# A change to a kernel

A Trainium2 kernel in raw Bass. Each change is traced through the code before it is run; then its result is given, and at the end why.

## The inputs

From the reference program:

~~~python
D_MODEL = 2048
BATCH = 1
SEQ = 256
DEPTH = 1
CHUNK = 64
MIX_WIDTH = D_MODEL
RWKV_WIDTH = MIX_WIDTH // 2
RWKV_HEAD = 64
RWKV_HEADS = RWKV_WIDTH // RWKV_HEAD
DECAY_LORA = max(32, int(round(1.8 * RWKV_WIDTH ** 0.5 / 32)) * 32)
ICL_LORA = max(32, int(round(1.8 * RWKV_WIDTH ** 0.5 / 32)) * 32)
GATE_LORA = max(32, int(round(0.6 * RWKV_WIDTH ** 0.8 / 32)) * 32)
DECAY_SCALE = math.exp(-0.5)
GN_EPS = 64e-5
SWA_WIDTH = MIX_WIDTH - RWKV_WIDTH
SWA_HEAD = 64
SWA_Q_HEADS = SWA_WIDTH // SWA_HEAD
SWA_KV_HEADS = 4
SWA_GROUP = SWA_Q_HEADS // SWA_KV_HEADS
WINDOW = 128
WINDOW_CHUNKS = WINDOW // CHUNK
ROPE_THETA = 500000.0
ROT_DIM = SWA_HEAD // 4
NEG_INF = -1e30
MEM_LEN = 256
X_HEADS = 4
X_HEAD = D_MODEL // X_HEADS
D_FF = int(round(8 * D_MODEL / 3 / 256)) * 256
CONV_WIDTH = 3
RMS_EPS = 1e-6
N_RWKV_IN = 3 * RWKV_WIDTH + DECAY_LORA + ICL_LORA + GATE_LORA
N_SWA_IN = (SWA_Q_HEADS + 2 * SWA_KV_HEADS) * SWA_HEAD
N_IN = N_RWKV_IN + N_SWA_IN
~~~

The reference program's inputs, by name, type and shape:

~~~text
x: float32 [1, 256, 2048]
mem: float32 [1, 256, 2048]
positions: int32 [1, 256]
norm_mix_pre: float32 [1, 2048]
norm_mix_post: float32 [1, 2048]
w_in: float32 [1, 2048, 4896]
shift_mu: float32 [1, 3360]
w0: float32 [1, 1024]
w_lora_up: float32 [1, 64, 1024]
a0: float32 [1, 1024]
a_lora_up: float32 [1, 64, 1024]
g_lora_up: float32 [1, 160, 1024]
k_k: float32 [1, 1024]
k_a: float32 [1, 1024]
r_k: float32 [1, 16, 64]
ln_x_w: float32 [1, 1024]
ln_x_b: float32 [1, 1024]
attn_sinks: float32 [1, 16]
w_out: float32 [1, 2048, 2048]
norm_cross_pre: float32 [1, 2048]
norm_cross_post: float32 [1, 2048]
mem_norm: float32 [2048]
wq_x: float32 [1, 2048, 2048]
wk_x: float32 [1, 2048, 2048]
wv_x: float32 [1, 2048, 2048]
wo_x: float32 [1, 2048, 2048]
norm_ffn_pre: float32 [1, 2048]
norm_ffn_post: float32 [1, 2048]
w_up: float32 [1, 2048, 10752]
conv_w: float32 [1, 3, 5376]
conv_b: float32 [1, 5376]
w_down: float32 [1, 5376, 2048]
~~~

## The kernel

This version passes the check below. Parts that the changes do not touch are left out, as marked.

~~~python
import math
import concourse.bass as bass
from concourse import mybir
from contextlib import ExitStack
F32, F32R, I32 = mybir.dt.float32, mybir.dt.float32r, mybir.dt.int32
ALU, ACT, AX = mybir.AluOpType, mybir.ActivationFunctionType, mybir.AxisListType
D, SEQ, MEM, P = 2048, 256, 256, 128
KT = D // P
TT = SEQ // P
CH = 64
NCH = SEQ // CH
RW, HD = 1024, 64
# ... lines 13 to 17 left out
XHEADS, XHD = 4, 512
DECAY_SCALE = math.exp(-0.5)
GN_EPS, RMS_EPS = 64e-5, 1e-6
# ... lines 21 to 23 left out
B_SWA, B_LORA, B_RKV, B_WK, B_WV, B_OUT, B_WQ, B_WO, B_UP, B_DOWN = 0, 3, 4, 10, 14, 18, 22, 26, 30, 51
N_UP, N_DOWN = 21, 4
# ... lines 26 to 31 stand in the diff
    return COLS if B_LORA <= g < B_WV or B_WQ <= g < B_WO or B_UP <= g < B_DOWN else ROWS
# ... lines 33 to 39 stand in the diff
    yield from [("rope",), H, H, H, ("swa_kT",), ("swa_qT", 0), H, H]
# ... lines 41 to 46 left out
def rwkv_steps():
    H = HERE
    yield from [("uv_zero", 0)]
    for G in range(4):
# ... lines 51 to 90 left out
def weave(steps, hus):
    hus = list(hus)
    out = [hus.pop(0) if s == HERE else s for s in steps]
    return out, hus
# ... lines 95 to 102 left out
    return out + hus[done:]
# ... lines 104 to 121 stand in the diff
            cross += spread(jobs, half_units(B_WQ + h + 1, B_WQ + h + 2))
# ... lines 123 to 129 stand in the diff
        for s in part:
# ... lines 131 to 137 left out
def build(nc, a, out):
    mix_steps, cross_steps, ffn_steps = schedule()
    ctx = ExitStack()
    with ctx:
        base = 16640
        def sb(name, shape, dt, at):
            return nc.alloc_sbuf_tensor_at(name, [P] + list(shape), dt, offset=base + at)
# ... lines 145 to 158 left out
        colA, colB, colC = const("colA", [P]), const("colB", [P]), const("colC", [P])
        ident, hones = const("ident", [P]), const("hones", [P])
# ... lines 161 to 166 left out
        ssq = const("ssq", [TT, 4])
        stat = const("stat", [8, TT])
        soft = const("soft", [6, 4])
        assert at[0] <= 106496, at
        R = 106496
        feat = sb("feat", [32, SEQ], F32, R)
        y_T = feat[:, 0:KT]
        junk = sb("junk", [D], F32, R + 16384)
        slot_at = [R + 32768 + 2048 * i for i in range(4)]
        lora = sb("lora", [3, SEQ], F32, R + 40960)
# ... lines 177 to 184 stand in the diff
        zq = sb("zq", [TT, 24, HD], F32, S + 16384)
# ... lines 186 to 189 left out
        rope = sb("rope", [4, 20, 8], F32, S + 40960)
# ... lines 191 to 197 left out
        decay, rate, kk, inv_norm, cum, exp_neg, k_new, y_grp, bonus0, bonus1 = (
            sb(name, [2, SEQ], F32, o) for name, o in zip(
                ("decay", "rate", "kk", "inv_norm", "cum", "exp_neg", "k_new", "y_grp", "bonus0", "bonus1"), slot_at))
        bonus = [bonus0, bonus1]
        y_sq, rstd, bonus_v, gate_g = decay, rate, kk, exp_neg
# ... lines 203 to 210 left out
        y_rows = sb("y_rows", [TT, D], F32, R + 16384)
        x_res = sb("x_res", [TT, D], F32, R + 32768)
        kx = sb("kx", [KT, MEM], F32, R + 49152)
        vx = sb("vx", [TT, 4, 512], F32, R + 65536)
        g_post = sb("g_post", [D], F32, R + 81920)
# ... lines 216 to 220 left out
        F = R + 86016
# ... lines 222 to 226 left out
        y_fin = sb("y_fin", [TT, D], F32, 65536)
        x_fin = sb("x_fin", [TT, D], F32, 81920)
        g_fin = sb("g_fin", [D], F32, F)
        acc = [ctx.enter_context(nc.psum_tensor(f"acc{i}", [P, 1024], F32)) for i in range(2)]
# ... lines 231 to 234 left out
        def S_(name):
            if name not in sems:
                sems[name] = ctx.enter_context(nc.semaphore(name))
            return sems[name]
        raw_loaded = [S_(f"raw_loaded{j}") for j in range(4)]
        rawd_loaded = [S_(f"rawd_loaded{j}") for j in range(RAW_D)]
        hi_ready, lo_ready, used = S_("hi_ready"), S_("lo_ready"), S_("used")
        evac_done = S_("evac_done")
# ... lines 243 to 254 left out
            eng.wait_ge(job_free[n % 2], n // 2 + 1)
# ... lines 256 to 261 stand in the diff
            return js[n % 2]
# ... lines 263 to 265 left out
            return 1 if c % 2 == 0 else 0
# ... lines 267 to 274 stand in the diff
                src[B_SWA + i] = (w_in, N_RWKV + 512 * i, 512)
# ... lines 276 to 295 left out
            with sp.Fori(0, N_UP) as b:
                for j in range(4):
                    sp.wait_ge(lo_ready, (b + B_UP) * HU + (2 * j + 2 - HU))
                    for part in range(2):
                        sp.dma_start(raw[:, j, :, part * 256:part * 256 + 256],
                                     a["w_up"][0, j * 512:(j + 1) * 512, bass.ds(b * 256 + part * DFF, 256)]
# ... lines 302 to 308 stand in the diff
                             a["w_down"][0, k * 256:(k + 1) * 256, bass.ds(b * 512, 512)]
# ... lines 310 to 312 left out
            with sp.Fori(1, N_DOWN) as b:
# ... lines 314 to 332 stand in the diff
            for name, c in (("w0", C_W0), ("a0", C_A0), ("k_k", C_KK), ("k_a", C_KA), ("ln_x_w", C_LNW), ("ln_x_b", C_LNB)):
                vec(name, 8, 0, c)
                n += 1
            pool.dma_start(pack[C_RK:C_RK + 8, 0, :], a["r_k"].rearrange("l (f h) d -> (l f) (h d)", h=2)).then_inc(S_("pack_loaded"), 16)
            pool.dma_start(pack[0:26, 1, :], a["shift_mu"][:, 0:26 * P].rearrange("l (f p) -> (l f) p", p=P)).then_inc(S_("pack_loaded"), 16)
            pool.dma_start(pack[26:27, 1, 0:32], a["shift_mu"][:, 26 * P:26 * P + 32]).then_inc(S_("pack_loaded"), 16)
            vec("conv_b", FT_FF, 1, CB_CB)
# ... lines 340 to 347 stand in the diff
                cnt[0] += 1
                ins.then_inc(marks, 1)
                pool.wait_ge(marks, cnt[0])
# ... lines 351 to 360 stand in the diff
            mark(nc.gpsimd.memset(lvl_t[:], 0.0))
# ... lines 362 to 383 left out
            nc.gpsimd.memset(reset[:].rearrange("p (c t) -> p c t", t=CH)[:, :, 0:1], 0.0).then_inc(S_("masks"), 1)
            produced(pool, "fill", 0, 2)
# ... lines 386 to 392 stand in the diff
                    produced(pool, "lora_wa", G - 1)
# ... lines 394 to 402 left out
            xv = a["x"].rearrange("b (t p) d -> p (b t) d", p=P)
            pool.dma_start(x_res[:], xv).then_inc(S_("xres_loaded"), 16)
            pool.dma_start(g_post[:], a["norm_mix_post"][0].partition_broadcast(P)).then_inc(S_("gpost_loaded"), 16)
# ... lines 406 to 414 stand in the diff
            pool.dma_start(x_fin[:], out.rearrange("b (t p) d -> p (b t) d", p=P)).then_inc(S_("x2_loaded"), 16)
            pool.wait_ge(S_("actl_ready"), N_UP)
            pool.dma_start(g_fin[:], a["norm_ffn_post"][0].partition_broadcast(P)).then_inc(S_("gpost_loaded"), 16)
        @block.scalar
        def _(act):
            A = nc.scalar.activation
            def w_high(q, g, k, n=512, up=False):
                j = k // 2
                if up:
                    act.wait_ge(raw_loaded[j], g * 32 + (32 - 16 * B_UP))
                else:
                    act.wait_ge(raw_loaded[j], g * 16 + 16)
                if not (isinstance(q, int) and q < SLOTS):
                    act.wait_ge(used, q + (1 - SLOTS))
                A(w_hi[:, k % SLOTS, :, 0:n], raw[:, j, 2 * (k % 2):2 * (k % 2) + 2, 0:n], ACT.Copy).then_inc(hi_ready, 1)
            def w_high_down(b, m):
                act.wait_ge(rawd_loaded[m % RAW_D], b * 48 + 16 * (m // RAW_D + 1))
                act.wait_ge(used, b * HD_DOWN + (Q_DOWN - 2 + m))
                A(w_hi[:, m % SLOTS_D], raw_d[:, m % RAW_D], ACT.Copy).then_inc(hi_ready, 1)
            def width(g):
                return 288 if g == B_LORA else 512
# ... lines 436 to 448 stand in the diff
                if g < B_SWA + 2:
                    A(zq[:, :, 8 * g:8 * g + 8, :].rearrange("p t h d -> p t (h d)"),
                      p[:].rearrange("p (t n) -> p t n", t=TT), ACT.Copy).then_inc(evac_done, 1)
# ... lines 452 to 475 left out
                elif B_WQ <= g < B_WO:
                    i = g - B_WQ
# ... lines 478 to 504 stand in the diff
                    g, j = s[1:]
# ... lines 506 to 515 left out
                elif s[0] == "swa_pT":
# ... lines 517 to 520 left out
                    A(prob_T[:, j].rearrange("p h t -> p (h t)"), p[:, 0:512], ACT.Copy).then_inc(job_free[n % 2], 1)
# ... lines 522 to 527 stand in the diff
                    for f in range(2):
# ... lines 529 to 531 left out
                elif what == "lora_g":
                    p = job_wait_full(act, n)
# ... lines 534 to 541 stand in the diff
                    act.wait_ge(S_("cum_ready"), G + 1)
                    A(decay[:], decay[:], ACT.Exp).then_inc(S_("exp_ready"), 1)
                    A(exp_neg[:], cum[:], ACT.Exp, scale=-1.0).then_inc(S_("exp_ready"), 1)
# ... lines 545 to 561 left out
                elif what == "scan_u":
                    p = job_wait_full(act, n)
                    h = half(s[2])
# ... lines 565 to 571 stand in the diff
# ... lines 572 to 575 left out
                    for j in range(TT):
                        last = A(xp[:, h % 2, j], p[:, j * 256:j * 256 + 256], ACT.Exp, bias=stat[:, 6, j:j + 1],
                                 scale=XHD ** -0.5, accum_out=stat[:, 7, j:j + 1])
# ... lines 579 to 587 left out
            def walk(steps):
                for n, *s in steps:
                    if s[0] == "hu":
                        g, k = s[1:]
                        lead(g, k)
# ... lines 593 to 613 stand in the diff
                            act.wait_ge(used, HU * FREE_AT[f])
# ... lines 615 to 618 left out
                        A(x_hi[:, 4 * i:4 * i + 4].rearrange("p f t -> p (f t)"),
                          y_T[:, 4 * i:4 * i + 4].rearrange("p f t -> p (f t)"), ACT.Copy).then_inc(xh_ready, 1)
                    elif s[0].startswith("swa"):
# ... lines 622 to 636 stand in the diff
                        for k in range(HU):
                            g2, k2 = (r, k + 3) if k + 3 < HU else (r + 1, k + 3 - HU)
                            if not (r == 1 and k + 3 >= HU):
                                w_high(b2 * (2 * HU) + ((g0 + g2) * HU + k2), b2 * 2 + (g0 + g2), k2)
                            elif g0 == B_OUT:
                                w_high(b2 * (2 * HU) + ((g0 + g2) * HU + k2), b2 * 2 + (g0 + g2), k2)
                            else:
                                act.wait_ge(raw_loaded[k2 // 2], b2 * (16 * 3) + 16 * (B_WO + 3))
# ... lines 645 to 651 stand in the diff
            walk(cross_steps)
# ... lines 653 to 694 stand in the diff
            V = nc.vector
            chain, counts = [0], {}
            def link(ins):
                chain[0] += 1
                ins.then_inc(S_("dve_chain"), 1)
                dve.wait_ge(S_("dve_chain"), chain[0])
            def give(ins, name):
                counts[name] = counts.get(name, 0) + 1
                ins.then_inc(S_(name), 1)
                dve.wait_ge(S_(name), counts[name])
            def free_job(ins, n):
                ins.then_inc(job_free[n % 2], 1)
                dve.wait_ge(job_free[n % 2], n // 2 + 1)
            def w_low(q, k, n=512):
                dve.wait_ge(hi_ready, q + 1)
                V.tensor_tensor(w_lo[:, k % SLOTS, :, 0:n], raw[:, k // 2, 2 * (k % 2):2 * (k % 2) + 2, 0:n],
                                w_hi[:, k % SLOTS, :, 0:n].bitcast(F32), ALU.subtract).then_inc(lo_ready, 1)
            def w_low_down(b, m):
                dve.wait_ge(hi_ready, b * HD_DOWN + (Q_DOWN + m + 1))
                V.tensor_tensor(w_lo[:, m % SLOTS_D], raw_d[:, m % RAW_D],
# ... lines 715 to 724 stand in the diff
                    dve.wait_ge(xh_ready, 4 * f + i - 1)
                gain = colA[:, G_COL[f] + 4 * i:G_COL[f] + 4 * i + 4].unsqueeze(2)
# ... lines 727 to 733 left out
            def angles():
# ... lines 735 to 770 left out
            def swa(n, s):
# ... lines 772 to 777 left out
                elif s[0] == "swa_scores":
                    g, j = s[1:]
                    consumed(dve, *s)
# ... lines 781 to 786 stand in the diff
                    link(V.tensor_tensor(s4[0].rearrange("p (h f) -> p h f", h=2), s4[0].rearrange("p (h f) -> p h f", h=2), sk, ALU.max))
# ... lines 788 to 814 left out
            def rwkv(n, s):
                what, G = s[0], s[1]
# ... lines 817 to 822 stand in the diff
                    give(V.tensor_tensor(inv_norm[:], kk[:], kk[:], ALU.mult), "kk_sq")
# ... lines 824 to 944 left out
            def lead(g, k):
                g2, k2 = (g, k + 3) if k + 3 < HU else (g + 1, k + 3 - HU)
# ... lines 947 to 955 stand in the diff
                        g, k = s[1:]
# ... lines 957 to 967 stand in the diff
                        dve.wait_ge(S_("trig_ready"), 1)
# ... lines 969 to 974 stand in the diff
                    elif s[0] == "rope":
# ... lines 976 to 978 left out
                    elif s[0].startswith("x_"):
# ... lines 980 to 1022 stand in the diff
# ... lines 1023 to 1039 left out
            def mult_block(i, r):
                dve.wait_ge(S_("gelu_ready"), i + 1)
                V.tensor_tensor(act32[:, r], gelu[:, r], acc[(B_UP + r) % 2][:, 512:1024].rearrange("p (f t) -> p f t", f=2),
                                ALU.mult).then_inc(evac_done, 1)
            def low_block(i, r):
# ... lines 1045 to 1073 stand in the diff
            def products(g, par, k, kind, f, n=512):
# ... lines 1075 to 1081 left out
                for kt in range(2):
                    x = 2 * k + kt
                    first, final = x == 0, x == KT - 1
# ... lines 1085 to 1091 left out
                    else:
                        for c in range(n // P + (n % P > 0)):
                            o = acc[par][:, SEQ * c:SEQ * c + SEQ]
                            cs = slice(P * c, P * c + P)
# ... lines 1096 to 1099 left out
            def begin(n):
                if n >= 2:
                    pe.wait_ge(job_free[n % 2], n // 2)
                return js[n % 2]
            def end(ins, n):
# ... lines 1105 to 1115 stand in the diff
                                           rows[:, t, P * (4 * i + c):P * (4 * i + c) + P], ident[:])
# ... lines 1117 to 1263 left out
            def cross(n, s):
# ... lines 1265 to 1281 left out
                            last = mm(p[:, SEQ * c:SEQ * c + SEQ], vx[:, m, h, P * c:P * c + P], xp_T[:, h % 2, m], m == 0, m == 1)
# ... lines 1283 to 1293 stand in the diff
                    elif s[0] == "hu":
# ... lines 1295 to 1304 left out
            def loop_rows(g0, f):
                with pe.Fori(0, 2) as b2:
                    for r in range(2):
                        for k in range(HU):
                            products(b2 * 2 + (g0 + r), (g0 + r) % 2, k, ROWS, f)
            walk(mix_steps)
            loop_rows(B_OUT, 2)
# ... lines 1312 to 1319 stand in the diff
                        products(i2 * 2 + (B_UP + 1 + r), (B_UP + 1 + r) % 2, k, COLS, None)
            with pe.Fori(0, N_DOWN // 2) as b2:
                for r in range(2):
                    par = (B_DOWN + r) % 2
# ... lines 1324 to 1355 left out
~~~

## The check

Each version is built for the chip and then run in the instruction-level simulator with its race detector on. The run must end, and the outputs must be finite and agree with the reference within bounds. A version can fail by a data race, a semaphore race, a deadlock, NaN or inf, wrong values, a read of memory that it has not written, or a refusal by the build. The simulator fills memory that was never written with NaN and refuses most reads of bytes that still belong to an earlier tile.

## Change 1, to the kernel above

~~~diff
--- before.py
+++ after.py
@@ -26,6 +26,7 @@
 HU = 8
 Q_DOWN = B_DOWN * HU
 HD_DOWN = FT_FF // 2
+AHEAD = 6
 SLOTS, SLOTS_D, RAW_D = 4, 3, 7
 COLS, ROWS = "cols", "rows"
 def kind_of(g):
@@ -33,7 +34,7 @@
 FIRST_OF_FILL = {B_SWA: 0, B_WK: 1, B_OUT: 2, B_WQ: 3, B_WO: 4, B_UP: 5}
 LEVELS = (2, 4, 8, 16, 32)
 HERE = ("hu",)
-NO_JOB = ("hu", "mem_norm", "fill_T", "rope", "uv_zero", "prep_kk", "prep_decay", "prep_k", "prep_bonus",
+NO_JOB = ("hu", "mem_sq", "mem_scale", "angles", "fill_T", "rope", "uv_zero", "prep_kk", "prep_decay", "prep_k", "prep_bonus",
           "prep_kr", "prep_bk", "gn_out")
 def swa_steps():
     H = HERE
@@ -104,18 +105,20 @@
 def half_units(g0, g1):
     return [("hu", g, k) for g in range(g0, g1) for k in range(HU)]
 def schedule():
-    mix = [("params",)] + [("fill", 0, i) for i in range(4)]
-    mix += half_units(B_SWA, B_SWA + 1) + [("mem_norm",)]
-    mix += half_units(B_SWA + 1, B_LORA)
+    H = HERE
+    mix, left = weave([("gain",), ("fill", 0, 0), ("fill", 0, 1), H, ("fill", 0, 2), H, ("fill", 0, 3), H, H, H,
+                       ("mem_sq",), H, H, ("params",), H, ("mem_scale",), H, H, ("angles",)],
+                      half_units(B_SWA, B_LORA))
+    mix += left
     steps, left = weave(swa_steps(), half_units(B_LORA, B_WK))
     mix += steps + left[:-2] + [("prep_kk", 0)] + left[-2:] + [("lora_wa", 0), ("kk_norm", 0)]
-    H = HERE
     steps, left = weave([("fill", 1, 0), ("fill", 1, 1), ("prep_decay", 0), H, ("fill", 1, 2), ("prep_k", 0), H,
                          ("fill", 1, 3), ("prep_bonus", 0), H, ("prep_kr", 0), ("prep_bk", 0), H]
                         + list(rwkv_steps()), half_units(B_WK, B_OUT))
     mix += steps + left
     mix += [("fill_T", 2, i) for i in range(4)]
-    cross = [("fill", 3, i) for i in range(4)] + half_units(B_WQ, B_WQ + 1)
+    cross, left = weave([("fill", 3, 0), ("fill", 3, 1), H, ("fill", 3, 2), H, ("fill", 3, 3)], half_units(B_WQ, B_WQ + 1))
+    cross += left
     for h in range(XHEADS):
         jobs = list(cross_jobs(h))
         if h < XHEADS - 1:
@@ -123,7 +126,8 @@
         else:
             cross += jobs
     cross += [("fill_T", 4, i) for i in range(4)]
-    ffn = [("fill", 5, i) for i in range(4)]
+    ffn, left = weave([("fill", 5, 0), ("fill", 5, 1), H, ("fill", 5, 2), H, ("fill", 5, 3)], half_units(B_UP, B_UP + 1))
+    ffn += left
     n, out = 0, []
     for part in (mix, cross, ffn):
         steps = []
@@ -177,8 +181,8 @@
         lora_w = sb("lora_w", [3, 2 * P], F32, R + 44032)
         stage = sb("stage", [2, 4, SEQ + 1], F32, R + 47104)
         fill_tmp = sb("fill_tmp", [2, 4, SEQ], F32, R + 47104)
-        pack = sb("pack", [3, P], F32, R + 47104)
-        pos_i = sb("pos_i", [P], I32, R + 47104 + 1536)
+        pack = sb("pack", [3, P], F32, R + 40960)
+        pos_i = sb("pos_i", [P], I32, R + 40960 + 1536)
         ang = sb("ang", [6, TT, 8], F32, R + 47104 + 2048)
         S = R + 55360
         rows0 = sb("rows0", [TT, D], F32, S)
@@ -256,6 +260,7 @@
         G_COL = {0: 0, 1: 16, 3: 32, 5: 48}
         C_W0, C_A0, C_KK, C_KA, C_RK, C_LNW, C_LNB = (64 + 8 * i for i in range(7))
         CB_MU, CB_CB, CB_POS = 0, 27, 96
+        N_PACK = 14
         block = ctx.enter_context(nc.Block())
         def job_wait_full(eng, n):
             eng.wait_ge(job_full[n % 2], n // 2 + 1)
@@ -267,8 +272,10 @@
         @block.sync
         def _(sp):
             xv = a["x"].rearrange("b (t p) d -> p (b t) d", p=P)
-            for j in range(TT):
-                sp.dma_start(rows0[:, j], xv[:, j]).then_inc(S_("x_loaded"), 16)
+            sp.dma_start(rows0[:, 0], xv[:, 0]).then_inc(S_("x_loaded0"), 16)
+            sp.wait_ge(S_("pack_zero"), 1)
+            sp.dma_start(pack[0:KT, 0, :], a["norm_mix_pre"].rearrange("l (f p) -> (l f) p", p=P)).then_inc(S_("gain_loaded"), 16)
+            sp.dma_start(rows0[:, 1], xv[:, 1]).then_inc(S_("x_loaded1"), 16)
             w_in = a["w_in"]
             src = {}
             for i in range(3):
@@ -302,7 +309,7 @@
                                      .rearrange("(k p) n -> p k n", p=P)).then_inc(raw_loaded[j], 16)
             def load_down(b, k, first):
                 if first:
-                    sp.wait_ge(lo_ready, Q_DOWN)
+                    sp.wait_ge(lo_ready, Q_DOWN - HU + 2 * (k // 2) + 2)
                 else:
                     sp.wait_ge(lo_ready, b * HD_DOWN + (Q_DOWN + k - RAW_D + 1))
                 sp.dma_start(raw_d[:, k % RAW_D],
@@ -314,19 +321,24 @@
                 for k in range(HD_DOWN):
                     load_down(b, k, False)
             ov = out.rearrange("b (t p) d -> p (b t) d", p=P)
-            for j in range(TT):
-                sp.wait_ge(S_("result"), j + 1)
-                sp.dma_start(ov[:, j], x_fin[:, j]).then_inc(S_("result_stored"), 16)
-            sp.wait_ge(S_("result_stored"), 16 * TT)
+            for c in range(4):
+                sp.wait_ge(S_("result"), TT * (c + 1))
+                cs = slice(512 * c, 512 * c + 512)
+                sp.dma_start(ov[:, :, cs], x_fin[:, :, cs]).then_inc(S_("result_stored"), 16)
+            sp.wait_ge(S_("result_stored"), 16 * 4)
         @block.gpsimd
         def _(pool):
             nc.gpsimd.memset(pack[:], 0.0).then_inc(S_("pack_zero"), 1)
             pool.wait_ge(S_("pack_zero"), 1)
+            nc.gpsimd.memset(ident[:], 0.0).then_inc(S_("ident_zero"), 1)
+            pool.wait_ge(S_("ident_zero"), 1)
+            nc.gpsimd.affine_select(out=ident[:], in_=ident[:], compare_op=ALU.not_equal, fill=1.0, base=0,
+                                    pattern=[[-1, P]], channel_multiplier=1).then_inc(S_("ident_ready"), 1)
             def vec(name, rows, t, row):
                 pool.dma_start(pack[row:row + rows, t, :],
                                a[name].rearrange("l (f p) -> (l f) p", p=P)).then_inc(S_("pack_loaded"), 16)
-            n = 0
-            for f, name in ((0, "norm_mix_pre"), (3, "norm_cross_pre"), (5, "norm_ffn_pre")):
+            n = 1
+            for f, name in ((3, "norm_cross_pre"), (5, "norm_ffn_pre")):
                 vec(name, 16, 0, G_COL[f])
                 n += 1
             pool.dma_start(pack[16:32, 0, :], a["mem_norm"].rearrange("(f p) -> f p", p=P)).then_inc(S_("pack_loaded"), 16)
@@ -340,8 +352,8 @@
             pool.dma_start(pack[0:3 * FT_FF, 2, :], a["conv_w"].rearrange("l w (f p) -> (l w f) p", p=P)).then_inc(S_("pack_loaded"), 16)
             pool.dma_start(pos_i[96:98, :], a["positions"].rearrange("b (t p) -> (b t) p", p=P)).then_inc(S_("pos_loaded"), 16)
             pool.dma_start(sink[:], a["attn_sinks"].partition_broadcast(P).rearrange("q l n -> q (l n)")).then_inc(S_("sink_loaded"), 16)
-            n += 6
-            assert n * 16 == 15 * 16
+            n += 5
+            assert n == N_PACK
             marks = S_("mask_step")
             cnt = [0]
             def mark(ins):
@@ -351,10 +363,7 @@
             def pick(ap, pattern, op, base_, cm, fill):
                 mark(nc.gpsimd.affine_select(out=ap, in_=ap, compare_op=op, fill=fill, base=base_,
                                              pattern=pattern, channel_multiplier=cm))
-            mark(nc.gpsimd.memset(ident[:], 0.0))
-            pick(ident[:], [[-1, P]], ALU.not_equal, 0, 1, 1.0)
-            S_("masks")
-            nc.gpsimd.memset(hones[:], 0.0).then_inc(S_("ident_ready"), 1)
+            mark(nc.gpsimd.memset(hones[:], 0.0))
             mark(nc.gpsimd.memset(mask_sc[:], 1.0))
             mark(nc.gpsimd.memset(mask_low[:], -1.0))
             mark(nc.gpsimd.memset(lvl_x[:], 0.0))
@@ -386,7 +395,7 @@
             produced(pool, "fill", 0, 3)
             mv = a["mem"].rearrange("b (t p) d -> p (b t) d", p=P)
             for j in range(TT):
-                pool.dma_start(rows0[:, j], mv[:, j]).then_inc(S_("mem_loaded"), 16)
+                pool.dma_start(rows0[:, j], mv[:, j]).then_inc(S_(f"mem_loaded{j}"), 16)
             for G in range(4):
                 c = slice(256 * G, 256 * G + 256)
                 if G:
@@ -406,9 +415,9 @@
             for b in range(4):
                 pool.dma_start(kx[:, 4 * b:4 * b + 4, :], kx_d[b].rearrange("p (f m) -> p f m", f=4)).then_inc(S_("kv_loaded"), 16)
                 pool.dma_start(vx[:, :, b, :], vx_d[b].rearrange("p (t n) -> p t n", t=2)).then_inc(S_("kv_loaded"), 16)
-            pool.wait_ge(S_("xres_ready"), TT)
+            pool.wait_ge(evac_done, B_WQ)
             pool.dma_start(g_post[:], a["norm_cross_post"][0].partition_broadcast(P)).then_inc(S_("gpost_loaded"), 16)
-            pool.wait_ge(S_("xres_ready"), 2 * TT)
+            pool.wait_ge(S_("xres_ready"), 16)
             pool.dma_start(out.rearrange("b (t p) d -> p (b t) d", p=P), x_res[:]).then_inc(S_("x2_stored"), 16)
             pool.wait_ge(S_("x2_stored"), 16)
             pool.wait_ge(used, Q_DOWN)
@@ -436,13 +445,10 @@
             def lead(g, k):
                 g2, k2 = (g, k + 3) if k + 3 < HU else (g + 1, k + 3 - HU)
                 w_high(g2 * HU + k2, g2, k2, width(g2), g2 >= B_UP)
-            def rows_out(dst, b, sq):
-                par = acc[sq]
+            def rows_squares(dst, b, par):
                 for j in range(TT):
-                    A(dst[:, j, bass.ds(b * 512, 512)], par[:, j * 512:j * 512 + 512], ACT.Copy)
-                    last = A(par[:, j * 512:j * 512 + 512], par[:, j * 512:j * 512 + 512], ACT.Square,
-                             accum_out=ssq[:, j, bass.ds(b, 1)])
-                last.then_inc(evac_done, 1)
+                    A(dst[:, j, bass.ds(b * 512, 512)], acc[par][:, j * 512:j * 512 + 512], ACT.Square,
+                      accum_out=ssq[:, j, bass.ds(b, 1)]).then_inc(S_("squared"), 1)
             def evac(g):
                 p = acc[g % 2]
                 act.wait_ge(used, HU * (g + 1))
@@ -478,27 +484,38 @@
                     A(y_T[:, 4 * i:4 * i + 4].rearrange("p f t -> p (f t)"), p[:], ACT.Copy).then_inc(evac_done, 1)
             def nf(g):
                 return 3 if g == B_LORA else 4
-            def stat_sqrt(i, sem):
-                act.wait_ge(S_(sem + "_ms"), 1)
-                A(stat[:, i], stat[:, i], ACT.Sqrt).then_inc(S_(sem + "_rt"), 1)
-            for j in range(TT):
-                act.wait_ge(S_("x_loaded"), 16 * TT)
-                A(junk[:], rows0[:, j], ACT.Square, accum_out=ssq[:, j, 0:1]).then_inc(S_("x_ssq"), 1)
-                act.wait_ge(S_("x_ssq"), j + 1)
-            stat_sqrt(0, "x")
-            for k in range(3):
-                w_high(k, 0, k)
+            def preload(name):
+                nc.scalar.preload_act_table_set(name)
+            logs = [0]
+            def log_exp(t, name):
+                logs[0] += 1
+                A(t, t, ACT.Ln).then_inc(S_("log_ready"), 1)
+                act.wait_ge(S_("log_ready"), logs[0])
+                A(t, t, ACT.Exp, scale=-0.5).then_inc(S_(name), 1)
+            def stat_root(i, name):
+                act.wait_ge(S_(name + "_ms"), 1)
+                log_exp(stat[:, i], name + "_inv")
+            def row_squares(rows, k, name):
+                for j in range(TT):
+                    act.wait_ge(S_(f"{name}_loaded{j}"), 16)
+                    A(junk[:], rows[:, j], ACT.Square, accum_out=ssq[:, j, k:k + 1]).then_inc(S_(name + "_ssq"), 1)
+                    act.wait_ge(S_(name + "_ssq"), j + 1)
+            def scale_rows(dst, src, i, name):
+                act.wait_ge(S_(name + "_inv"), 1)
+                for c in range(4):
+                    A(dst[:, 1, 512 * c:512 * c + 512], src[:, 1, 512 * c:512 * c + 512], ACT.Copy,
+                      scale=stat[:, i, 1:2]).then_inc(S_(name + "_rows1"), 1)
+            preload("natural_log_exp_and_others")
+            row_squares(rows0, 0, "x")
+            stat_root(0, "x")
+            scale_rows(rows0, rows0, 0, "x")
+            w_high(0, 0, 0)
+            w_high(1, 0, 1)
             def fill_high(f, i, src):
                 if i == 0 and f:
                     act.wait_ge(used, HU * FREE_AT[f])
                 consumed(act, "fill", f, i)
                 A(x_hi[:, 4 * i:4 * i + 4].rearrange("p f t -> p (f t)"), src.rearrange("p f t -> p (f t)"), ACT.Copy).then_inc(xh_ready, 1)
-            logs = [0]
-            def inv_root(t, name):
-                logs[0] += 1
-                A(t[:], t[:], ACT.Ln).then_inc(S_("log_ready"), 1)
-                act.wait_ge(S_("log_ready"), logs[0])
-                A(t[:], t[:], ACT.Exp, scale=-0.5).then_inc(S_(name), 1)
             def swa(n, s):
                 if s[0] == "swa_scores":
                     p = job_wait_full(act, n)
@@ -522,6 +539,7 @@
             def rwkv(n, s):
                 what, G = s[0], s[1]
                 if what == "lora_wa":
+                    preload("sigmoid_and_others")
                     p = job_wait_full(act, n)
                     if G >= 2:
                         act.wait_ge(S_("yt_ready"), G - 1)
@@ -534,8 +552,9 @@
                     act.wait_ge(S_("kr_ready"), min(G + 2, 4))
                     A(gate_g[:].rearrange("p f t -> p (f t)"), p[:, 0:512], ACT.Copy).then_inc(job_free[n % 2], 1)
                 elif what == "kk_norm":
+                    preload("natural_log_exp_and_others")
                     consumed(act, *s)
-                    inv_root(inv_norm, "kk_rt")
+                    log_exp(inv_norm[:], "kk_rt")
                 elif what == "prep_k":
                     if G == 0:
                         produced(act, "swa_qT", 3)
@@ -565,7 +584,7 @@
                     A(uv[h, s[2]].rearrange("p i d -> p (i d)"), p[h, 0:256], ACT.Copy).then_inc(job_free[n % 2], 1)
                 elif what == "gn_var":
                     consumed(act, *s)
-                    inv_root(rstd, "gn_rt")
+                    log_exp(rstd[:], "gn_rt")
             def cross(n, s):
                 h = s[1]
                 if s[0] == "x_scores":
@@ -593,21 +612,25 @@
                         if k == HU - 1:
                             evac(g)
                             if g == B_LORA:
+                                preload("sigmoid_and_others")
                                 act.wait_ge(S_("shifted"), 1)
                                 A(lora[0:64, 0], lora[0:64, 0], ACT.Tanh).then_inc(S_("lora_act"), 1)
                                 A(lora[:, 1], lora[:, 1], ACT.Sigmoid).then_inc(S_("lora_act"), 1)
                                 A(lora[0:32, 2], lora[0:32, 2], ACT.Sigmoid).then_inc(S_("lora_act"), 1)
-                    elif s[0] == "mem_norm":
-                        for j in range(TT):
-                            act.wait_ge(S_("mem_loaded"), 16 * TT)
-                            A(junk[:], rows0[:, j], ACT.Square, accum_out=ssq[:, j, 1:2]).then_inc(S_("mem_ssq"), 1)
-                            act.wait_ge(S_("mem_ssq"), j + 1)
-                        stat_sqrt(1, "mem")
+                    elif s[0] == "mem_sq":
+                        row_squares(rows0, 1, "mem")
+                    elif s[0] == "mem_scale":
+                        stat_root(1, "mem")
+                        scale_rows(rows0, rows0, 1, "mem")
+                    elif s[0] == "angles":
                         act.wait_ge(S_("ang_ready"), 1)
                         A(trig[:].rearrange("p a t i -> p (a t i)"), ang[:, 1:3].rearrange("p a t i -> p (a t i)"), ACT.Sin).then_inc(S_("trig_ready"), 1)
+                        preload("natural_log_exp_and_others")
                     elif s[0] == "fill":
                         f, i = s[1:]
                         fill_high(f, i, fill_buf(f, i))
+                        if (f, i) == (0, 0):
+                            w_high(2, 0, 2)
                     elif s[0] == "fill_T":
                         f, i = s[1:]
                         if i == 0:
@@ -622,15 +645,19 @@
                         swa(n, s)
                     elif s[0].startswith("x_"):
                         cross(n, s)
-                    elif s[0] not in ("params", "rope"):
+                    elif s[0] not in ("gain", "params", "rope"):
                         rwkv(n, s)
             def residual(i):
-                stat_sqrt(2 + i, f"post{i}")
+                stat_root(2 + i, f"post{i}")
                 if i < 2:
-                    for j in range(TT):
-                        act.wait_ge(S_("xres_ready"), TT * i + j + 1)
-                        A(y_rows[:, j], x_res[:, j], ACT.Square, accum_out=ssq[:, j, 0:1]).then_inc(S_(f"pre{i}_ssq"), 1)
-                    stat_sqrt(5, f"pre{i}")
+                    for c in range(4):
+                        for j in range(TT):
+                            act.wait_ge(S_("xres_ready"), 8 * i + 2 * c + j + 1)
+                            last = A(y_rows[:, j, 512 * c:512 * c + 512], x_res[:, j, 512 * c:512 * c + 512], ACT.Square,
+                                     accum_out=ssq[:, j, c:c + 1])
+                    last.then_inc(S_(f"pre{i}_ssq"), 1)
+                    stat_root(5, f"pre{i}")
+                    scale_rows(y_rows, x_res, 5, f"pre{i}")
             def loop_rows(g0):
                 with act.Fori(0, 2) as b2:
                     for r in range(2):
@@ -645,7 +672,7 @@
                                 act.wait_ge(used, b2 * (2 * HU) + ((g0 + g2) * HU + k2 + 1 - SLOTS))
                                 A(w_hi[:, k2 % SLOTS], raw[:, k2 // 2, 2 * (k2 % 2):2 * (k2 % 2) + 2], ACT.Copy).then_inc(hi_ready, 1)
                         act.wait_ge(used, b2 * (2 * HU) + (g0 + r + 1) * HU)
-                        rows_out(y_rows, b2 * 2 + r, (g0 + r) % 2)
+                        rows_squares(y_rows, b2 * 2 + r, (g0 + r) % 2)
             walk(mix_steps)
             loop_rows(B_OUT)
             residual(0)
@@ -653,42 +680,57 @@
             loop_rows(B_WO)
             residual(1)
             walk(ffn_steps)
-            def up_step(i, r, last, first):
+            def up_step(i, r, last):
                 for k in range(HU):
                     if not (last and k + 3 >= HU):
                         g2, k2 = (0, k + 3) if k + 3 < HU else (1, k + 3 - HU)
                         w_high(i * HU + ((B_UP + g2) * HU + k2), i + (B_UP + g2), k2, 512, True)
-                    if not first and k == 2:
+                    if k == 2:
                         act.wait_ge(S_("conv_ready"), i)
                         A(gelu[:, 1 - r], conv[:, 1 - r], ACT.Gelu).then_inc(S_("gelu_ready"), 1)
-                    if not first and k == 5:
+                    if k == 5:
                         act.wait_ge(evac_done, i + B_UP)
                         A(act_hi[:, bass.ds(i * 2 - 2, 2)], act32[:, 1 - r], ACT.Copy).then_inc(S_("acth_ready"), 1)
+                if last:
+                    w_high_down(0, 0)
+                    w_high_down(0, 1)
+                gate_out(i, r)
+            def gate_out(i, r):
                 act.wait_ge(used, i * HU + (B_UP + 1) * HU)
                 A(gate[:, r, :, 2:SEQ + 2], acc[(B_UP + r) % 2][:, 0:512].rearrange("p (f t) -> p f t", f=2), ACT.Copy).then_inc(S_("gate_ready"), 1)
+            preload("gelu_and_others")
             act.wait_ge(S_("gate_zero"), 1)
             act.wait_ge(S_("x2_stored"), 16)
-            up_step(0, 0, False, True)
-            up_step(1, 1, False, False)
+            gate_out(0, 0)
+            up_step(1, 1, False)
             with act.Fori(1, (N_UP - 1) // 2) as i2:
-                up_step(i2 * 2, 0, False, False)
-                up_step(i2 * 2 + 1, 1, False, False)
-            up_step(N_UP - 1, 0, True, False)
+                up_step(i2 * 2, 0, False)
+                up_step(i2 * 2 + 1, 1, False)
+            up_step(N_UP - 1, 0, True)
+            w_high_down(0, 2)
+            w_high_down(0, 3)
             act.wait_ge(S_("conv_ready"), N_UP)
             A(gelu[:, 0], conv[:, 0], ACT.Gelu).then_inc(S_("gelu_ready"), 1)
+            w_high_down(0, 4)
             act.wait_ge(evac_done, B_DOWN)
             A(act_hi[:, FT_FF - 2:FT_FF], act32[:, 0], ACT.Copy).then_inc(S_("acth_ready"), 1)
-            with act.Fori(0, N_DOWN // 2) as b2:
-                w_high_down(b2 * 2, 0)
-                w_high_down(b2 * 2, 1)
+            w_high_down(0, 5)
+            preload("natural_log_exp_and_others")
+            def down_pair(b, last):
                 for r in range(2):
-                    for m in range(2, HD_DOWN):
-                        w_high_down(b2 * 2 + r, m)
-                    if r == 0:
-                        w_high_down(b2 * 2 + 1, 0)
-                        w_high_down(b2 * 2 + 1, 1)
-                    act.wait_ge(used, b2 * (2 * HD_DOWN) + (Q_DOWN + (r + 1) * HD_DOWN))
-                    rows_out(y_fin, b2 * 2 + r, (B_DOWN + r) % 2)
+                    for m in range(2 if r else AHEAD, HD_DOWN):
+                        w_high_down(b + r, m)
+                    if not (last and r):
+                        w_high_down(b + (r + 1), 0)
+                        w_high_down(b + (r + 1), 1)
+                    act.wait_ge(used, b * HD_DOWN + (Q_DOWN + (r + 1) * HD_DOWN))
+                    rows_squares(y_fin, b + r, (B_DOWN + r) % 2)
+                if not last:
+                    for m in range(2, AHEAD):
+                        w_high_down(b + 2, m)
+            with act.Fori(0, N_DOWN // 2 - 1) as b2:
+                down_pair(b2 * 2, False)
+            down_pair(N_DOWN - 2, True)
             residual(2)
         @block.vector
         def _(dve):
@@ -715,10 +757,13 @@
                                 w_hi[:, m % SLOTS_D].bitcast(F32), ALU.subtract).then_inc(lo_ready, 1)
             def bc(t, shape):
                 return t.broadcast_to(shape)
-            def mean_square(i, k, name):
-                give(V.tensor_scalar(stat[:, i], ssq[:, :, k], 1.0 / D, RMS_EPS, ALU.mult, ALU.add), name + "_ms")
-                dve.wait_ge(S_(name + "_rt"), 1)
-                link(V.reciprocal(stat[:, i], stat[:, i]))
+            def mean_square(i, sums, name):
+                give(V.tensor_scalar(stat[:, i], sums, 1.0 / D, RMS_EPS, ALU.mult, ALU.add), name + "_ms")
+            def scale_rows(dst, src, i, name):
+                dve.wait_ge(S_(name + "_inv"), 1)
+                for c in range(4):
+                    V.tensor_scalar(dst[:, 0, 512 * c:512 * c + 512], src[:, 0, 512 * c:512 * c + 512],
+                                    stat[:, i, 0:1], None, ALU.mult).then_inc(S_(name + "_rows0"), 1)
             def fill(n, f, i):
                 p = job_wait_full(dve, n)
                 if i >= 2:
@@ -781,6 +826,7 @@
                     pr = prob[:, j]
                     if j == 0:
                         link(V.memset(prob[0:64, 0, :, 64:128], NEG_INF))
+                    dve.wait_ge(S_("sink_loaded"), 16)
                     sk = sink[:, 4 * g:4 * g + 4].rearrange("p (f h) -> p h f", h=2)
                     s4 = [soft[:, i] for i in range(5)]
                     link(V.tensor_reduce(s4[0], pr, AX.X, ALU.max))
@@ -817,6 +863,8 @@
                 r, k, v = (feat[:, i + 2 * G:i + 2 * G + 2] for i in (0, 16, 24))
                 col = lambda c, f: colA[:, c + 2 * G + f:c + 2 * G + f + 1]
                 if what == "prep_kk":
+                    if G == 0:
+                        dve.wait_ge(S_("masks"), 1)
                     for f in range(2):
                         last = V.tensor_scalar(kk[:, f], k[:, f], col(C_KK, f), None, ALU.mult)
                     link(last)
@@ -947,9 +995,15 @@
                 w_low(g2 * HU + k2, k2, 288 if g2 == B_LORA else 512)
             def walk(steps):
                 for n, *s in steps:
-                    if s[0] == "params":
+                    if s[0] == "gain":
                         p = job_wait_full(dve, n)
-                        for i, t in enumerate((colA, colB, colC)):
+                        free_job(V.tensor_copy(colA[:, 0:KT], p[:, 0:KT]), n)
+                    elif s[0] == "params":
+                        dve.wait_ge(S_("pos_loaded"), 16)
+                        give(V.tensor_copy(pack[96:98, 1], pos_i[96:98]), "pos_float")
+                        p = job_wait_full(dve, n)
+                        V.tensor_copy(colA[:, KT:P], p[:, KT:P])
+                        for i, t in ((1, colB), (2, colC)):
                             last = V.tensor_copy(t[:], p[:, P * i:P * i + P])
                         free_job(last, n)
                     elif s[0] == "hu":
@@ -957,11 +1011,13 @@
                         lead(g, k)
                         if k == HU - 1 and B_LORA <= g < B_WK:
                             shift(g)
-                    elif s[0] == "mem_norm":
+                    elif s[0] == "mem_sq":
+                        pass
+                    elif s[0] == "mem_scale":
                         dve.wait_ge(S_("mem_ssq"), TT)
-                        mean_square(1, 1, "mem")
-                        for j in range(TT):
-                            give(V.tensor_scalar(rows0[:, j], rows0[:, j], stat[:, 1, j:j + 1], None, ALU.mult), "mem_rows")
+                        mean_square(1, ssq[:, :, 1], "mem")
+                        scale_rows(rows0, rows0, 1, "mem")
+                    elif s[0] == "angles":
                         dve.wait_ge(xh_ready, 4)
                         V.memset(v_win[64:128, 0], 0.0).then_inc(S_("vwin_zero"), 1)
                         angles()
@@ -969,6 +1025,8 @@
                         V.memset(stage[:, :, :, 0:1], 0.0).then_inc(S_("stage_zero"), 1)
                     elif s[0] == "fill":
                         fill(n, *s[1:])
+                        if tuple(s[1:]) == (0, 0):
+                            w_low(2, 2)
                     elif s[0] == "fill_T":
                         f, i = s[1:]
                         low_fill(f, i, y_T[:, 4 * i:4 * i + 4])
@@ -980,43 +1038,47 @@
                         cross(n, s)
                     else:
                         rwkv(n, s)
-            def residual(i, y, x, g, last_block):
+            def rows_out(dst, b, par, i, g):
+                dve.wait_ge(S_("gpost_loaded"), 16 * (i + 1))
+                for j in range(TT):
+                    dve.wait_ge(S_("squared"), b * 2 + (8 * i + j + 1))
+                    last = V.tensor_tensor(dst[:, j, bass.ds(b * 512, 512)], acc[par][:, j * 512:j * 512 + 512],
+                                           g[:, bass.ds(b * 512, 512)], ALU.mult)
+                last.then_inc(evac_done, 1)
+            def residual(i, y, x, last_block):
+                dve.wait_ge(S_("squared"), 8 * (i + 1))
                 dve.wait_ge(evac_done, last_block)
-                link(V.tensor_reduce(stat[:, 2 + i], ssq[:], AX.X, ALU.add))
-                give(V.tensor_scalar(stat[:, 2 + i], stat[:, 2 + i], 1.0 / D, RMS_EPS, ALU.mult, ALU.add), f"post{i}_ms")
-                dve.wait_ge(S_(f"post{i}_rt"), 1)
-                link(V.reciprocal(stat[:, 2 + i], stat[:, 2 + i]))
-                dve.wait_ge(S_("gpost_loaded"), 16 * (i + 1))
+                link(V.tensor_reduce(stat[:, 7], ssq[:], AX.X, ALU.add))
+                mean_square(2 + i, stat[:, 7], f"post{i}")
+                dve.wait_ge(S_(f"post{i}_inv"), 1)
                 dve.wait_ge(S_("x2_loaded" if i == 2 else "xres_loaded"), 16)
-                for j in range(TT):
-                    link(V.scalar_tensor_tensor(y[:, j], y[:, j], stat[:, 2 + i, j:j + 1], g[:], ALU.mult, ALU.mult))
-                    give(V.tensor_tensor(x[:, j], x[:, j], y[:, j], ALU.add), "result" if i == 2 else "xres_ready")
+                for c in range(4):
+                    cs = slice(512 * c, 512 * c + 512)
+                    for j in range(TT):
+                        V.scalar_tensor_tensor(x[:, j, cs], y[:, j, cs], stat[:, 2 + i, j:j + 1], x[:, j, cs],
+                                               ALU.mult, ALU.add).then_inc(S_("result" if i == 2 else "xres_ready"), 1)
                 if i < 2:
-                    dve.wait_ge(S_(f"pre{i}_ssq"), TT)
-                    mean_square(5, 0, f"pre{i}")
-                    for j in range(TT):
-                        give(V.tensor_scalar(y[:, j], x[:, j], stat[:, 5, j:j + 1], None, ALU.mult), f"pre{i}_rows")
-            def loop_rows(g0):
+                    dve.wait_ge(S_(f"pre{i}_ssq"), 1)
+                    link(V.tensor_reduce(stat[:, 7], ssq[:], AX.X, ALU.add))
+                    mean_square(5, stat[:, 7], f"pre{i}")
+                    scale_rows(y, x, 5, f"pre{i}")
+            def loop_rows(g0, i):
                 with dve.Fori(0, 2) as b2:
-                    for m in range(2 * HU):
-                        w_low(b2 * (2 * HU) + (g0 * HU + m + 3), (m + 3) % HU)
+                    for r in range(2):
+                        for k in range(HU):
+                            w_low(b2 * (2 * HU) + ((g0 + r) * HU + k + 3), (k + 3) % HU)
+                        rows_out(y_rows, b2 * 2 + r, (g0 + r) % 2, i, g_post)
             dve.wait_ge(S_("x_ssq"), TT)
-            mean_square(0, 0, "x")
-            for j in range(TT):
-                give(V.tensor_scalar(rows0[:, j], rows0[:, j], stat[:, 0, j:j + 1], None, ALU.mult), "x_rows")
-            dve.wait_ge(S_("pos_loaded"), 16)
-            dve.wait_ge(S_("pack_zero"), 1)
-            give(V.tensor_copy(pack[96:98, 1], pos_i[96:98]), "pos_float")
-            dve.wait_ge(S_("masks"), 1)
-            dve.wait_ge(S_("sink_loaded"), 16)
-            for k in range(3):
-                w_low(k, k)
+            mean_square(0, ssq[:, :, 0], "x")
+            scale_rows(rows0, rows0, 0, "x")
+            w_low(0, 0)
+            w_low(1, 1)
             walk(mix_steps)
-            loop_rows(B_OUT)
-            residual(0, y_rows, x_res, g_post, B_WQ)
+            loop_rows(B_OUT, 0)
+            residual(0, y_rows, x_res, B_WQ)
             walk(cross_steps)
-            loop_rows(B_WO)
-            residual(1, y_rows, x_res, g_post, B_UP)
+            loop_rows(B_WO, 1)
+            residual(1, y_rows, x_res, B_UP)
             walk(ffn_steps)
             dve.wait_ge(xh_ready, 4 * 5 + 4)
             dve.wait_ge(S_("x2_stored"), 16)
@@ -1045,29 +1107,45 @@
                 dve.wait_ge(S_("acth_ready"), i + 1)
                 V.tensor_tensor(act_lo[:, bass.ds(i * 2, 2)], act32[:, r], act_hi[:, bass.ds(i * 2, 2)].bitcast(F32),
                                 ALU.subtract).then_inc(S_("actl_ready"), 1)
-            def up_step(i, r, first, last):
+            def up_step(i, r, last):
                 for k in range(HU):
-                    if not first and k == 0:
+                    if k == 0:
                         conv_block(i - 1, 1 - r)
-                    if not first and k == 3:
+                    if k == 3:
                         mult_block(i - 1, 1 - r)
-                    if not first and k == 6:
+                    if k == 6:
                         low_block(i - 1, 1 - r)
                     if not (last and k + 3 >= HU):
                         w_low(i * HU + (B_UP * HU + k + 3), (k + 3) % HU)
-            up_step(0, 0, True, False)
-            up_step(1, 1, False, False)
+            up_step(1, 1, False)
             with dve.Fori(1, (N_UP - 1) // 2) as i2:
-                up_step(i2 * 2, 0, False, False)
-                up_step(i2 * 2 + 1, 1, False, False)
-            up_step(N_UP - 1, 0, False, True)
+                up_step(i2 * 2, 0, False)
+                up_step(i2 * 2 + 1, 1, False)
+            up_step(N_UP - 1, 0, True)
+            w_low_down(0, 0)
+            w_low_down(0, 1)
             conv_block(N_UP - 1, 0)
+            w_low_down(0, 2)
+            w_low_down(0, 3)
             mult_block(N_UP - 1, 0)
+            w_low_down(0, 4)
             low_block(N_UP - 1, 0)
-            with dve.Fori(0, N_DOWN // 2) as b2:
-                for m in range(2 * HD_DOWN):
-                    w_low_down(b2 * 2 + m // HD_DOWN, m % HD_DOWN)
-            residual(2, y_fin, x_fin, g_fin, B_DOWN + N_DOWN)
+            w_low_down(0, 5)
+            def down_pair(b, last):
+                for r in range(2):
+                    for m in range(2 if r else AHEAD, HD_DOWN):
+                        w_low_down(b + r, m)
+                    if not (last and r):
+                        w_low_down(b + (r + 1), 0)
+                        w_low_down(b + (r + 1), 1)
+                    rows_out(y_fin, b + r, (B_DOWN + r) % 2, 2, g_fin)
+                if not last:
+                    for m in range(2, AHEAD):
+                        w_low_down(b + 2, m)
+            with dve.Fori(0, N_DOWN // 2 - 1) as b2:
+                down_pair(b2 * 2, False)
+            down_pair(N_DOWN - 2, True)
+            residual(2, y_fin, x_fin, B_DOWN + N_DOWN)
         @block.tensor
         def _(pe):
             T = nc.tensor
@@ -1105,11 +1183,12 @@
                 ins.then_inc(job_full[n % 2], 1)
             def mm(o, l, r, start=True, stop=True):
                 return T.matmul(o, l, r, start=start, stop=stop, skip_group_check=True)
-            ROWS_OF = {0: (rows0, "x_rows"), 1: (rows0, "mem_rows"), 3: (y_rows, "pre0_rows"), 5: (y_rows, "pre1_rows")}
+            ROWS_OF = {0: (rows0, "x"), 1: (rows0, "mem"), 3: (y_rows, "pre0"), 5: (y_rows, "pre1")}
             def fill(n, f, i):
                 p = begin(n)
-                rows, ready = ROWS_OF[f]
-                pe.wait_ge(S_(ready), TT)
+                rows, name = ROWS_OF[f]
+                pe.wait_ge(S_(name + "_rows0"), i + 1)
+                pe.wait_ge(S_(name + "_rows1"), i + 1)
                 for c in range(4):
                     for t in range(TT):
                         last = T.transpose(p[:, SEQ * c + P * t:SEQ * c + P * t + P],
@@ -1283,11 +1362,15 @@
                 end(last, n)
             def walk(steps):
                 for n, *s in steps:
-                    if s[0] == "params":
+                    if s[0] == "gain":
+                        p = begin(n)
+                        pe.wait_ge(S_("ident_ready"), 1)
+                        pe.wait_ge(S_("gain_loaded"), 16)
+                        end(T.transpose(p[:, 0:KT], pack[0:KT, 0], ident[0:KT, 0:KT]), n)
+                    elif s[0] == "params":
                         p = begin(n)
                         pe.wait_ge(S_("pos_float"), 1)
-                        pe.wait_ge(S_("pack_loaded"), 15 * 16)
-                        pe.wait_ge(S_("masks"), 1)
+                        pe.wait_ge(S_("pack_loaded"), N_PACK * 16)
                         for i in range(3):
                             last = T.transpose(p[:, P * i:P * i + P], pack[:, i], ident[:])
                         end(last, n)
@@ -1312,8 +1395,6 @@
             walk(cross_steps)
             loop_rows(B_WO, 4)
             walk(ffn_steps)
-            for k in range(HU):
-                products(B_UP, B_UP % 2, k, COLS, 5)
             with pe.Fori(0, (N_UP - 1) // 2) as i2:
                 for r in range(2):
                     for k in range(HU):
~~~

### Trace

1. Hunks in order.
 - AHEAD=6. NO_JOB: `mem_norm` becomes `mem_sq`, `mem_scale`, `angles`.
 - Schedule: fill 0, 3 and 5 are woven with half units; B_UP's first block becomes walked `hu` steps.
 - `pack`, `pos_i` move to R+40960.
 - SP: norm gain DMA, split x loads, earlier down loads, result stored by column quarter.
 - Pool: ident first, N_PACK=14, `mem_loaded0/1`, new waits for `g_post` and `x_res`.
 - ACT: `rows_squares`, Ln/Exp roots, `scale_rows`, table preloads, up and down tail.
 - DVE: `gain`, split `params`, `rows_out`, chunked residual, up and down tail.
 - PE: `gain` job, fill waits per quarter, B_UP products removed from the explicit list.

2. Pack address. pack is 3*128*4 = 1536 B and pos_i 512 B: R+40960 to R+43008. Slots end at 32768+8192 = 40960; lora covers 40960 to 44032; lora_w starts at 44032. Does lora overwrite pack? The printed lora writers start at B_LORA (block 3), where ACT evac first waits `used` >= 32. PE transposes pack in `params`, during block 0. Ordered. The old place is now fill_tmp, used by fill 0 before params, so the move is needed.

3. Pack counts. DMAs on pack_loaded: two gains, mem_norm, six vecs, r_k, two shift_mu, conv_b, conv_w = 14. The counter gives 1+2+6+5 = 14. The 15th, norm_mix_pre, is on `gain_loaded`, which PE waits for in `gain`, before `params`. SP waits `pack_zero` before that DMA. DVE's pos copy no longer waits pack_zero, but pos_loaded comes from a DMA issued after Pool waited it. Closed.

4. Gain. The transpose of pack[0:16,0] with ident[0:16,0:16] fills p[:,0:16]; DVE copies to colA[:,0:16]. Fill 0 uses columns 0 to 15 (G_COL[0]=0). `params` fills KT to 128 later, before fill 1 reads column 16. Closed.

5. Masks. PE and DVE lost their early `masks` waits. DVE now waits at prep_kk(0). PE's ident is covered by `ident_ready`, on the affine_select itself. hones is consumed for kk_norm, which follows prep_kk's `kk_sq`; PE's own wait there is left out. The printed swa lines use a memset and sink, and sink has its new wait.

6. Row norms. DVE writes stat, incrementing `x_ms`; ACT does Ln, waits log_ready, then Exp with -0.5, giving x^-0.5. DVE scales row tile 0 after `x_inv`; ACT scales tile 1 after the same. DVE previously waited x_ssq>=2, so ACT's square read of tile 0 is over. PE fill i reads columns 512i to 512i+511 and waits both row semaphores >= i+1. Exact match. mem DMA into rows0 waits on fill(0,3). junk (R+16384 to R+24576) lies in feat tiles 16 to 23, not yet written.

7. Weave. Order: gain, f0, f1, k0, f2, k1, f3, k2... Half unit k needs tiles 2k, 2k+1, so fill k//2: k1 needs f0, k2 needs f1. If products waited for the whole fill, PE would stop at k0; but the old schedule already put H after fill(1,1), so its wait must be finer. ACT preloads units 0, 1, then 2 after f0; lead(k0) makes unit 3 and lead(k1) unit 4, needing used>=1, which k0 gives. `angles` waits xh_ready 4, so ang over fill_tmp is safe from ACT's reads.

8. Row evacuation. ACT squares acc[par][:,512j..] into y_rows, incrementing `squared`. DVE waits b*2+8i+j+1: block 0 j=0 gives 1, i=0 b=3 j=1 gives 8, i=2 b=3 j=1 gives 24. Each j is one 2 KiB bank. Can ACT and DVE collide? While DVE reads bank j=0, ACT reads bank j=1; the Trainium skill says different banks do not collide. The overwrite of y_rows follows the same wait.

9. evac_done: B_OUT blocks 18–21 by DVE, 22–25 by ACT, 26–29 by DVE, 30–50 by mult_block: one each. Pool's g_post reload waits 22, after all i=0 reads. g_post's first load must precede B_OUT's rows_out; Pool's lines just before it are left out.

10. Residual. xres_ready goes 8 per residual; ACT waits 8i+2c+j+1, at most 16; Pool waits 16. ACT's square into y_rows follows DVE's read of that quarter. ssq is rewritten after the linked reduction. stat[:,7] is shared with cross's accumulator, but ACT crosses only after pre0_ms. Result: TT*(c+1) = 2, 4, 6, 8, matching the eight increments.

11. B_UP as hu. ACT lead(30,0) makes unit 3 with raw_loaded >= 30*32+32-480 = 512 = 16*30+32. evac(30) waits used 248 and, in the printed branches, matches none; B_WQ's elif ends the function. gate_out(0,0) then evacuates. DVE lead gives the same w_low units as the old up_step(0).

12. Down start. raw_d slot k is 4096 B; SP waits Q_DOWN-8+2*(k//2)+2, exactly when raw j=k//2 was last subtracted, provided both start at one address (that line is left out). w_hi slot 0 was last unit Q_DOWN-4; w_high_down(0,0) waits used Q_DOWN-2. m=1 and m=2 need Q_DOWN-2 and Q_DOWN-1 and wait Q_DOWN-1 and Q_DOWN.

13. Can the tail deadlock? ACT's w_high_down(0,3) waits used Q_DOWN+1, before the last Gelu. PE must finish down unit 0: acc[1], freed by mult_block(19), evac_done 50; activations 0,1, ready long before; weights from w_low_down(0,0), which DVE does before conv_block(20). m=4 needs unit 1, m=5 unit 2, whose w_low_down(0,2) comes before mult. No cycle, if PE waits per activation pair and not for all 21; those lines are left out, and a wait for all would deadlock here.

14. down_pair: ACT and DVE both run m=6..20, next 0,1, evacuate, 2..20, next 0,1, evacuate, next 2..5. The loop makes one trip (b=0), then b=2 with last. Units 4*21 on each engine, same order. g_fin waits actl_ready 21, given by low_block(20) before down_pair.

15. Ranking. No printed line fails. The riskiest access is the early down weights over raw and the waits on `used` before the last Gelu; the first closes by `Q_DOWN - HU + 2 * (k // 2) + 2`, the second rests on PE's hidden per-unit wait. The forecast is a pass, with deadlock as the alternative.

Verdict before the run: it passes the check (chance of passing: 75 in 100).

### Result

The version passed the check.

## Why change 1 passed

A near version read memory that it had not written, or went out of bounds:

~~~text
RuntimeError: Attempt to read data for sbuf tensor fill_tmp_76 (id: 33) accessed memory that's potentially conflicting with
  - pack_77 (line 148, 
~~~

From that version to this one:

~~~diff
--- before.py
+++ after.py
@@ -182,6 +182,6 @@
         stage = sb("stage", [2, 4, SEQ + 1], F32, R + 47104)
         fill_tmp = sb("fill_tmp", [2, 4, SEQ], F32, R + 47104)
-        pack = sb("pack", [3, P], F32, R + 47104)
-        pos_i = sb("pos_i", [P], I32, R + 47104 + 1536)
+        pack = sb("pack", [3, P], F32, R + 40960)
+        pos_i = sb("pos_i", [P], I32, R + 40960 + 1536)
         ang = sb("ang", [6, TT, 8], F32, R + 47104 + 2048)
         S = R + 55360
~~~

The place most easily broken is `pack`. In the old schedule `("params",)` came first, so its transposes of `pack` preceded every fill, and `pack` could share R+47104 with `fill_tmp`. Now `("fill", 0, 0)` to `("fill", 0, 3)` precede `("params",)`, so `pack` stays live through the fills.

`fill_tmp` takes 2·4·256·4 = 8192 B, R+47104 to R+55296. At the old address `pack` (1536 B) and `pos_i` (512 B) lay wholly inside it. The near version kept that address, and its message names a read of `fill_tmp` conflicting with `pack`. Which instruction read is not named; likely a fill 0 read.

The line that holds is `pack = sb("pack", [3, P], F32, R + 40960)`, with `pos_i` 1536 B above. `pack` ends at R+42496 and `pos_i` at R+43008, after the four slots (ending R+40960) and inside `lora`, which ends at R+44032. By the printed evacuation code `lora` belongs to block 3, behind `used` >= 32, while `params` stands before the last half unit of block 0.

The rule comes from the code and the message: buffers sharing an address need disjoint live times. What the old address would do on a chip is not run.

The trace in hindsight. Step 2 decided it: it saw that fill 0 now uses `fill_tmp` before `params`, and that the new bytes are free until `lora`. Step 15 ranked the early down weights as riskiest, while the near version failed on the address step 2 had closed. Steps 2, 5, 7, 9, 12 and 13 rested partly on left-out lines: the `lora` writers, PE's `hones` wait, PE's wait per fill, Pool's lines before the first `g_post` load, the base of `raw_d`, and PE's wait on activation pairs. The pass settles these for the simulator: in particular PE cannot wait for all 21 activation blocks before down unit 0, since that would deadlock.

To carry over. When a schedule change moves a buffer's last read past other work, recompute in bytes which buffers share its address and check that none is used in the lengthened interval.
